# A change to a kernel

A Trainium2 kernel in Tile for eight cores. Each change is traced through the code before it is run; then its result is given, and at the end why.

## The inputs

From the reference program:

~~~python
D_MODEL = 1024
BATCH = 1
SEQ = 512
DEPTH = 2
D_MLSTM = D_MODEL
N_MLSTM_HEADS = 4
MLSTM_HEAD_DIM = D_MLSTM // N_MLSTM_HEADS
D_CONV = D_MODEL
N_CONV_GROUPS = 8
D_MIX = D_MLSTM + D_CONV
D_IN_PROJ = 2 * D_MLSTM + 2 * D_CONV
MLSTM_CONV_K = 4
CONFORMER_CONV_K = 31
CHUNK = 128
D_FF = 4 * D_MODEL
N_ADA = 6
EPS = 1e-6
kernel_name = "hybrid_mlstm_conformer_conv_sandwich_adaln"
_drawn_inputs = setup_float32
def setup_float32(seed: int = 0) -> dict:
    key = jax.random.key(0)
    ks = jax.random.split(key, 26)
    f32 = jnp.float32
    def nrm(k, shape, fan_in, scale=1.0):
        return jax.random.normal(k, shape, f32) * (scale * fan_in ** -0.5)
    def gain(k, shape):
        return 1.0 + 0.05 * jax.random.normal(k, shape, f32)
    def small(k, shape):
        return 0.02 * jax.random.normal(k, shape, f32)
    H = N_MLSTM_HEADS
    ig_bias = 0.1 * jax.random.normal(ks[24], (DEPTH, H), f32)
    fg_bias = jnp.linspace(3.0, 6.0, H, dtype=f32)[None, :] + 0.1 * jax.random.normal(ks[25], (DEPTH, H), f32)
    return {
        "x": jax.random.normal(ks[0], (BATCH, SEQ, D_MODEL), f32),
        "c": jax.random.normal(ks[1], (BATCH, D_MODEL), f32),
        "w_ada": nrm(ks[2], (DEPTH, D_MODEL, N_ADA * D_MODEL), D_MODEL, 0.5),
        "b_ada": small(ks[3], (DEPTH, N_ADA * D_MODEL)),
        "g_pre_mix": gain(ks[4], (DEPTH, D_MODEL)),
        "g_post_mix": gain(ks[5], (DEPTH, D_MODEL)),
        "g_pre_mlp": gain(ks[6], (DEPTH, D_MODEL)),
        "g_post_mlp": gain(ks[7], (DEPTH, D_MODEL)),
        "w_in": nrm(ks[8], (DEPTH, D_MODEL, D_IN_PROJ), D_MODEL),
        "w_conv_m": nrm(ks[9], (DEPTH, MLSTM_CONV_K, D_MLSTM), MLSTM_CONV_K),
        "b_conv_m": small(ks[10], (DEPTH, D_MLSTM)),
        "w_q": nrm(ks[11], (DEPTH, H, MLSTM_HEAD_DIM, MLSTM_HEAD_DIM), MLSTM_HEAD_DIM),
        "w_k": nrm(ks[12], (DEPTH, H, MLSTM_HEAD_DIM, MLSTM_HEAD_DIM), MLSTM_HEAD_DIM),
        "w_v": nrm(ks[13], (DEPTH, H, MLSTM_HEAD_DIM, MLSTM_HEAD_DIM), MLSTM_HEAD_DIM),
        "w_gates": nrm(ks[14], (DEPTH, 3 * D_MLSTM, 2 * H), 3 * D_MLSTM),
        "b_gates": jnp.concatenate([ig_bias, fg_bias], axis=-1),
        "g_mh": gain(ks[15], (DEPTH, D_MLSTM)),
        "w_dw": nrm(ks[16], (DEPTH, CONFORMER_CONV_K, D_CONV), CONFORMER_CONV_K),
        "b_dw": small(ks[17], (DEPTH, D_CONV)),
        "g_cn": gain(ks[18], (DEPTH, D_CONV)),
        "b_cn": small(ks[19], (DEPTH, D_CONV)),
        "w_out": nrm(ks[20], (DEPTH, D_MIX, D_MODEL), D_MIX),
        "w_ff1": nrm(ks[21], (DEPTH, D_MODEL, D_FF), D_MODEL),
        "w_ff2": nrm(ks[22], (DEPTH, D_FF, D_MODEL), D_FF),
    }
def setup_float32(seed=0):
    import zlib
    import numpy as np
    out = dict(_drawn_inputs(seed))
    spreads = {}
    factors = {'g_post_mlp': 2.709,
     'b_conv_m': 5.358,
     'g_mh': 15.881,
     'b_dw': 4.791,
     'g_cn': 12.353,
     'b_cn': 31.842,
     'g_post_mix': 2.725}
    for name, (base, spread) in spreads.items():
        noise = np.random.default_rng([zlib.crc32(name.encode()), seed]).standard_normal(out[name].shape)
        drawn = base * np.exp(spread * noise) if base else spread * noise
        out[name] = __import__('jax').numpy.asarray(drawn.astype(out[name].dtype))
    for name, factor in factors.items():
        out[name] = (out[name] * factor).astype(out[name].dtype)
    return out
def setup_inputs():
    return {k: jnp.asarray(v).astype(jnp.bfloat16) for k, v in setup_float32(0).items()}
~~~

## The kernel

This version passes the check below. Parts that the changes do not touch are left out, as marked.

~~~python
from concourse import mybir, bass
from concourse.kernels.custom_comms.mesh import (
    tile_mesh_allgather_device,
    tile_mesh_alltoall_device,
    tile_mesh_einops_device,
)
BF = mybir.dt.bfloat16
F32 = mybir.dt.float32
A = mybir.AluOpType
AF = mybir.ActivationFunctionType
AX = mybir.AxisListType
GROUPS = [list(range(8))]
EPS = 1e-6
DEPTH = 2
NH = 2
# ... lines 16 to 34 left out
P_DW, P_BDW, P_GCN, P_BCN, P_GMH, P_BCM, P_WCM = 0, 31, 32, 33, 34, 35, 37
P_GQM, P_GPF, P_GQF, P_ADA, P_GPM = 45, 53, 61, 69, 117
P_N = 125
def kernel(tc, ins, outs):
    nc = tc.nc
    out = outs[0]
    V, S, T, P = nc.vector, nc.scalar, nc.tensor, nc.gpsimd
# ... lines 42 to 44 left out
    with es:
        cst = es.enter_context(tc.sbuf_pool(name="cst", bufs=1))
        wk = es.enter_context(tc.sbuf_pool(name="wk", bufs=2))
        psp = es.enter_context(tc.psum_pool(name="ps", bufs=1))
        NSLOT = {"big": 4, "s": 2, "sm": 2}
        def pst(name, tag, dt=F32):
            return psp.tile([128, 512 if dt == F32 else 1024], dt, name=name, tag=tag, bufs=NSLOT[tag])
        LAT = 0.15
        free = {"PE": 0.0, "ACT": 0.0, "DVE": 0.0, "POOL": 0.0, "DMA": 0.0}
# ... lines 54 to 56 left out
        events = {}
        tasks = []
        cur = [None]
        class Task:
            def __init__(self, gen, prio, ready=None):
                self.gen, self.prio = gen, prio
                self.ready = ready if ready is not None else (cur[0].end + LAT if cur[0] else 0.0)
                self.end = self.ready
                self.req, self.last = None, None
                tasks.append(self)
            def advance(self):
                prev, cur[0] = cur[0], self
                try:
                    self.req = next(self.gen)
                except StopIteration:
                    self.req = None
                    tasks.remove(self)
                cur[0] = prev
        def emit(key):
            events[key] = cur[0].end
        def rel(tag):
            slots[tag].append(cur[0].end + LAT)
        def run():
            while tasks:
# ... lines 81 to 118 left out
                s0, t0_ = min(cands, key=lambda c: c[0])
                eng = t0_.req[0]
                same = [c for c in cands if c[1].req[0] == eng and c[0] <= s0 + 0.1]
                st, t = min(same, key=lambda c: (c[1].prio, c[0]))
                for tag in (t.req[2] if len(t.req) > 2 else ()):
                    slots[tag].sort()
                    slots[tag].pop(0)
                t.end = st + t.req[1]
                free[eng] = t.end
# ... lines 128 to 134 stand in the diff
            return wadaA[l][:, m:m + 8, :] if m < 16 else wadaB[l][:, m - 16:m - 8, :]
        wxm = [cst.tile([128, 8, 256], BF, name=f"wxm{l}") for l in range(DEPTH)]
        wzg = [cst.tile([128, 3, 8, 128], BF, name=f"wzg{l}") for l in range(DEPTH)]
        wqkv = [cst.tile([128, 3, 2, 256], BF, name=f"wqkv{l}") for l in range(DEPTH)]
        wo = [cst.tile([128, 2, 1024], BF, name=f"wo{l}") for l in range(DEPTH)]
# ... lines 140 to 145 stand in the diff
        xin = [cst.tile([128, 256], BF, name=f"xin{h}") for h in range(NH)]
# ... lines 147 to 159 stand in the diff
                nc.sync.dma_start(
# ... lines 161 to 166 stand in the diff
            if l:
                o.append((prowu[l][0:48, :], rows("b_ada", l)))
                o.append((prowu[l][48:56, :], rows("g_pre_mix", l)))
            o.append((t[P_WCM:P_WCM + 8, :], ins["w_conv_m"][l, :, :].rearrange("k (s c) -> k s c", c=128)))
            o.append((t[P_BCM:P_BCM + 2, :], ins["b_conv_m"][l, :].rearrange("(s c) -> s c", c=128)))
            o.append((t[P_DW:P_DW + 31, :], ins["w_dw"][l, :, :]))
            o.append((t[P_BDW:P_BDW + 1, :], ins["b_dw"][l:l + 1, :]))
# ... lines 174 to 182 stand in the diff
            return ins["w_in"][l, :, bass.ds(c0, n)].rearrange("(k p) c -> p k c", p=128)
        def gate_loads(l):
            gv = ins["w_gates"][l, :, :].rearrange("(x p h) g -> p x h g", p=128, h=4)
            o = [(wgr[l][:, 0:4, :], gv[:, 0:4, bass.ds(head, 1), :].rearrange("p x h g -> p x (h g)"))]
            for i in range(2):
                xo = 4 + sub if i == 0 else 5 - sub
                o.append((wgr[l][:, 4 + i, :], gv[:, bass.ds(xo, 1), bass.ds(head, 1), :].rearrange("p x h g -> p x (h g)")))
            return o
        def qkv_loads(l):
            wv = ins["w_v"][l, 0, :, :].rearrange("(s p) e -> p s e", p=128)
# ... lines 193 to 202 left out
        def ada_loads(l, m0, m1):
            return [(wada(l, m), ins["w_ada"][l, :, m * 128:(m + 8) * 128].rearrange("p (m c) -> p m c", c=128)) for m in range(m0, m1, 8)]
        def tail_loads(l):
            o = [(wo[l][:, 0, :], ins["w_out"][l, bass.ds(pid * 128, 128), :]),
                 (wo[l][:, 1, :], ins["w_out"][l, bass.ds(pid * 128 + 1024, 128), :])]
            f1 = ins["w_ff1"][l, :, :].rearrange("(k p) c -> p k c", p=128)
            f2 = ins["w_ff2"][l, :, :].rearrange("(k p) c -> p k c", p=128)
            o += [(wf1[l][:, k:k + 2, :], f1[:, k:k + 2, :]) for k in range(0, 8, 2)]
            o += [(wf2[l][:, k:k + 1, :], f2[:, k:k + 1, :]) for k in range(4)]
            return o
# ... lines 213 to 219 stand in the diff
        sync_dep = mybir.DependencyInfo(mybir.DependencyClass.Sync, mybir.DependencyReason.DATA)
        big = []
        est = 8.0
        for key, dst, src in plan:
            i = nc.sync.dma_start(out=dst, in_=src)
            n = 1
            for d in dst.shape:
                n *= d
# ... lines 228 to 235 stand in the diff
        onesb = cst.tile([128, 128], BF, name="onesb")
        V.memset(onesb[:], 1.0)
        idf = cst.tile([128, 128], F32, name="idf")
        P.affine_select(out=idf[:], in_=ones[:], pattern=[[-1, 128]], compare_op=A.is_equal, fill=0.0, base=0, channel_multiplier=1)
        sel = cst.tile([32, 4, 2, 128], BF, name="sel")
        def mk_sel(g):
            for j in range(2):
                P.affine_select(
                    out=sel[:, g, j, :].rearrange("s (t q a) -> s t q a", t=2, q=4),
                    in_=onesb[0:32, :].rearrange("s (t q a) -> s t q a", t=2, q=4),
                    pattern=[[0, 2], [-2, 4], [0, 16]], compare_op=A.is_equal, fill=0.0, base=-j - 8 * g, channel_multiplier=1,
# ... lines 247 to 249 left out
        idb = cst.tile([128, 128], BF, name="idb")
        V.tensor_copy(out=idb[:], in_=idf[:])
        epsc = cst.tile([128, 1], F32, name="epsc")
# ... lines 253 to 257 left out
        V.tensor_tensor(out=blk[:, :, 0, :], in0=idv[:, :, 0, :], in1=idv[:, :, 1, :], op=A.add)
        V.tensor_tensor(out=blk[:, :, 1, :], in0=idv[:, :, 2, :], in1=idv[:, :, 3, :], op=A.add)
        V.tensor_tensor(out=blk[:, :, 0, :], in0=blk[:, :, 0, :], in1=blk[:, :, 1, :], op=A.add)
        V.tensor_scalar(out=blk[:, :, 0, :], in0=blk[:, :, 0, :], scalar1=1.0 / 1024, scalar2=None, op0=A.mult)
# ... lines 262 to 264 left out
        c_e = cst.tile([128, 1], F32, name="c_e")
        S.activation(out=c_e[:], in_=c_sb[:], func=AF.Exp, scale=-1.0)
        V.tensor_scalar(out=c_e[:], in0=c_e[:], scalar1=1e30, scalar2=1.0, op0=A.min, op1=A.add)
        V.reciprocal(c_e[:], c_e[:])
# ... lines 269 to 291 stand in the diff
            yield "wait", f"par{l}"
            for s in range(2):
                yield "DVE", 0.35
                for k in range(4):
# ... lines 296 to 317 stand in the diff
            yield "DVE", 0.5
            wg16 = wk.tile([128, 6, 4, 2, 2], BF, name="wg16", tag="wg16")
            for e2 in range(2):
                V.tensor_scalar(
                    out=wg16[:, :, :, e2, :], in0=wgr[l][:].rearrange("p x (g h) -> p x h g", g=2),
                    scalar1=0.5, scalar2=None, op0=A.mult)
            for e2 in range(2):
                for t in range(2):
                    V.tensor_scalar(
                        out=b16[l][:].rearrange("p (h e) t g -> p h e t g", e=2)[:, :, e2, t, :],
                        in0=bgr[l][:].rearrange("p (g h) -> p h g", g=2),
                        scalar1=0.125, scalar2=None, op0=A.mult)
            wT = wk.tile([128, 3, 2, 256], BF, name="wT", tag="wT", bufs=1)
            for i in range(3):
                yield "PE", 0.25, ("big",)
                pt = pst("pt", "big", BF)
                for s in range(2):
                    for d in range(2):
                        T.transpose(pt[:, (s * 2 + d) * 128:(s * 2 + d + 1) * 128], wqkv[l][:, i, d, s * 128:(s + 1) * 128], idb[:])
                yield "ACT", 0.5
                S.copy(out=wT[:, i, :, :].rearrange("p s d -> p (s d)"), in_=pt[:, 0:512])
                rel("big")
            def rows16(x):
                return wg16[:, x, :, :, :].rearrange("p h e g -> p (h e g)")
            yield "PE", 0.3, ("sm",)
            pg = pst("pg", "sm")
            for d in range(2):
                n = 0
                for i in range(2):
                    for s in range(2):
                        T.matmul(pg[:, d * 16:(d + 1) * 16], lhsT=wT[:, i, s, d * 128:(d + 1) * 128], rhs=rows16(i * 2 + s), start=(n == 0), stop=(n == 3))
                        n += 1
            for d in range(2):
                for s in range(2):
                    T.matmul(pg[:, 32 + d * 16:32 + (d + 1) * 16], lhsT=wT[:, 2, s, d * 128:(d + 1) * 128], rhs=rows16(4 + s), start=(s == 0), stop=(s == 1))
            yield "DVE", 0.2
            V.tensor_copy(out=wgc[l][:].rearrange("p s g -> p (s g)"), in_=pg[:, 0:32])
            V.tensor_copy(out=wgm[l][:].rearrange("p s g -> p (s g)"), in_=pg[:, 32:64])
            rel("sm")
            emit(f"wg{l}")
        def ada(l, m0, m1, ld):
            n = (m1 - m0) * 8
            yield "wait", ld
            yield "PE", 0.06 * n, ("sm",)
            pa = pst("pa", "sm")
            for i in range(n):
                T.matmul(pa[:, i:i + 1], lhsT=wada(l, (m0 * 8 + i) // 8 * 8)[:, i % 8, :], rhs=c_act[:], start=True, stop=True)
# ... lines 365 to 367 left out
            rel("sm")
            every = wk.tile([128, 8, n], F32, name="ade", tag=f"ade{n}", bufs=1)
            yield "POOL", 0.3
            tile_mesh_allgather_device(tc, every[:], mine[:, 0:n], "R p f -> S p R f", replica_groups=GROUPS, stream="m")
# ... lines 372 to 382 stand in the diff
            kinds = []
            for m in range(m0, m1):
                c = slice((m - m0) * 8, (m - m0) * 8 + 8)
                w = "m" if m < 3 else "f"
                if m % 3 == 0:
                    kinds.append(("sh", w))
                elif m % 3 == 1:
                    kinds.append(("g", w))
                    V.scalar_tensor_tensor(out=mb[:, c], in0=mod[:, c], scalar=1.0, in1=pc(l, P_GPM if w == "m" else P_GPF, 8), op0=A.add, op1=A.mult)
# ... lines 392 to 395 left out
            pt = pst("pgt", "sm", BF)
            T.transpose(pt[0:n, 0:128], mb[:, 0:n], idb[:])
            yield "DVE", 0.2
            rw = cst.tile([32, 128], BF, name=f"rw{l}{m0}")
# ... lines 400 to 415 left out
        xs = [cst.tile([128, 256], F32, name=f"xs{h}") for h in range(NH)]
        msx = {}
        hT = {}
        def exchange(mb):
            yield "delay", 0.5
            yield "DMA", 2.9 * mb
            yield "delay", 0.5
        def h_send(h, l, which):
            yield "ACT", 0.3
            rsx = wk.tile([128, 1], F32, name="rsx", tag=f"rsx{h}")
            S.activation(out=rsx[:], in_=msx[h][:], func=AF.Ln, bias=epsc[:])
            S.activation(out=rsx[:], in_=rsx[:], func=AF.Exp, scale=-0.5)
            yield "wait", f"g{l}{which}"
            yield "DVE", 0.4
            hx = wk.tile([128, 256], BF, name="hx", tag=f"hx{h}")
            V.scalar_tensor_tensor(out=hx[:], in0=xs[h][:], scalar=rsx[:], in1=GX[l, which][:], op0=A.mult, op1=A.mult)
# ... lines 432 to 440 stand in the diff
            rel("sm")
            yield "POOL", 0.3
            ht = wk.tile([128, 8, 2, 2, 4, 16], BF, name="ht", tag=f"ht{h}", bufs=1)
            tile_mesh_allgather_device(tc, ht[:].rearrange("p r j t q a -> p r (j t q a)"), hs[:], "R p f -> S p R f", replica_groups=GROUPS, stream=f"h{h}")
            hT[h, l, which] = ht
# ... lines 446 to 458 stand in the diff
            yield "DVE", 0.1
            ms = wk.tile([128, 1], F32, name="ms", tag=f"ms{h}")
# ... lines 461 to 467 stand in the diff
            tile_mesh_einops_device(
                tc, yin[:], send[:].rearrange("p t c -> p (t c)"),
                rearrange="R (S a) (b c) -> S (b a) R c", sizes={"a": 16, "b": 8},
                replica_groups=GROUPS, stream=f"h{h}")
            yield from exchange(0.5)
            yield "wait", f"gt{l}{which}"
            yield "PE", 1.0, ("s",)
            py = pst("py", "s")
# ... lines 476 to 479 left out
            tt = wk.tile([128, 256], F32, name="tt", tag=f"tt{h}", bufs=1)
            V.tensor_tensor(out=tt[:], in0=py[:, 0:256], in1=GT[l, which][:], op=A.mult)
            yield "ACT", 0.36
            junk = wk.tile([128, 256], BF, name="junk", tag="junk")
            S.activation(out=junk[:], in_=py[:, 0:256], func=AF.Square, accum_out=st[:, 0:1])
            rel("s")
            n = 1
            if nxt is not None:
                n = 3
                yield "ACT", 0.4
                junk2 = wk.tile([128, 256], BF, name="junk2", tag="junk2")
                S.activation(out=junk2[:], in_=tt[:], func=AF.Square, accum_out=st[:, 2:3])
                junk3 = wk.tile([128, 256], BF, name="junk3", tag="junk3")
                V.scalar_tensor_tensor(out=junk3[:], in0=tt[:], scalar=2.0, in1=xs[h][:], op0=A.mult, op1=A.mult, accum_out=st[:, 1:2])
            yield "PE", 0.1, ("sm",)
            pr = pst("pr", "sm")
            T.matmul(pr[:, 0:n], lhsT=blkm, rhs=st[:, 0:n], start=True, stop=True)
            yield "ACT", 0.4
            rs = wk.tile([128, 1], F32, name="rs", tag=f"rs{h}")
            S.activation(out=rs[:], in_=pr[:, 0:1], func=AF.Ln, bias=epsc[:])
            S.activation(out=rs[:], in_=rs[:], func=AF.Exp, scale=-0.5)
            if nxt is not None:
                yield "DVE", 0.5
                v = wk.tile([128, 1], F32, name="v", tag=f"v{h}")
                V.tensor_scalar(out=v[:], in0=pr[:, 2:3], scalar1=rs[:], scalar2=pr[:, 1:2], op0=A.mult, op1=A.add)
                ms = wk.tile([128, 1], F32, name="ms", tag=f"ms{h}")
                V.scalar_tensor_tensor(out=ms[:], in0=v[:], scalar=rs[:], in1=msx[h][:], op0=A.mult, op1=A.add)
                V.tensor_scalar(out=ms[:], in0=ms[:], scalar1=0.0, scalar2=None, op0=A.max)
                msx[h] = ms
            rel("sm")
            if nxt is not None:
                free["DVE"] += 0.4
                V.scalar_tensor_tensor(out=xs[h][:], in0=tt[:], scalar=rs[:], in1=xs[h][:], op0=A.mult, op1=A.add)
                yield from h_send(h, *nxt)
            else:
                yield "DVE", 0.4
                xo = wk.tile([128, 256], BF, name="xo", tag="xo")
                V.scalar_tensor_tensor(out=xo[:], in0=tt[:], scalar=rs[:], in1=xs[h][:], op0=A.mult, op1=A.add)
                yield "POOL", 0.3
                xa = wk.tile([128, 8, 256], BF, name="xa", tag=f"yin{h}", bufs=1)
                tile_mesh_allgather_device(tc, xa[:], xo[:], "R p f -> S p R f", replica_groups=GROUPS, stream=f"h{h}")
                yield from exchange(0.5)
                for t in range(2):
                    for q in range(4):
# ... lines 524 to 526 left out
        def h_k(ht, kt):
            q, j = kt // 2, kt % 2
            return ht[:, :, j, :, q, :].rearrange("p r t a -> p t r a")
        def v3(ap):
            return ap.rearrange("p (t r a) -> p t r a", t=2, r=8)
# ... lines 532 to 541 stand in the diff
                yield "DVE", 0.2
                V.tensor_scalar(out=e[:], in0=e[:], scalar1=1e18, scalar2=None, op0=A.min)
            yield "ACT", 0.75
            S.activation(out=e[:], in_=e[:], func=AF.Ln, bias=onec[:])
            sg = wk.tile([128, 256], BF, name="sg", tag=f"sg{tagp}", bufs=1)
            S.activation(out=sg[:], in_=e[:], func=AF.Exp, scale=-1.0)
            rel(f"sge{h}")
            res.append(sg)
# ... lines 550 to 557 stand in the diff
            acol[l] = cst.tile([128, 4], F32, name=f"acol{l}")
        def matmul8(dst, w, ht, tag_first=()):
            for k in range(8):
                if k % 4 == 0:
                    yield ("PE", 0.47, tag_first) if k == 0 else ("PE", 0.47)
                T.matmul(v3(dst(k)), lhsT=w[:, k, :], rhs=h_k(ht, k), start=(k == 0), stop=(k == 7))
        def m_xm(h, l):
            t0 = h * 256
            yield "wait", f"ld_xm{l}"
            yield "wait", f"ht{h}{l}m"
            ht = hT[h, l, "m"]
# ... lines 569 to 575 left out
            def ev(m):
                dst = xmT[l][:, m, 3 + t0:3 + t0 + 256]
# ... lines 578 to 589 left out
        def m_conv4(h, l):
            t0 = h * 256
# ... lines 592 to 595 left out
            def silu(s):
# ... lines 597 to 601 left out
                res = []
# ... lines 603 to 614 left out
        def m_gates(h, l):
            t0 = h * 256
# ... lines 617 to 693 left out
            def wexp(sc):
                W = wk.tile([128, 256], BF, name="W", tag=f"W{h}{sc}", bufs=1)
                Ws[sc] = W
                bias = acol[l][:, sc:sc + 1]
# ... lines 698 to 728 left out
        def m_glu(h, l):
            t0 = h * 256
            yield "wait", f"ld_zg{l}"
            yield "wait", f"ht{h}{l}m"
            ht = hT[h, l, "m"]
# ... lines 734 to 740 left out
            def chain():
                res = []
# ... lines 743 to 753 left out
        def m_z(h, l):
            yield "wait", f"ld_zg{l}"
            yield "wait", f"ht{h}{l}m"
            ht = hT[h, l, "m"]
# ... lines 758 to 763 left out
            res = []
# ... lines 765 to 767 left out
        def m_v(h, l):
            t0 = h * 256
# ... lines 770 to 782 left out
        def m_qk(h, l):
            t0 = h * 256
# ... lines 785 to 806 left out
        def m_attn(h, l):
# ... lines 808 to 871 left out
            pt = pst("phn", "sm", BF)
            for t in range(2):
                T.transpose(pt[:, t * 128:(t + 1) * 128], hn[:, t, :], idb[:])
            yield "DVE", 0.4
            V.scalar_tensor_tensor(out=hm[:], in0=pt[:, 0:256], scalar=pc(l, P_GMH), in1=st_[h, "sgz"][:], op0=A.mult, op1=A.mult)
            rel("sm")
            emit(f"hm{h}{l}")
        def m_conv31(h, l):
            at, t0 = aT[l], h * 256
            yield "wait", f"d31{l}"
# ... lines 882 to 898 stand in the diff
                yield "ACT", 0.65
                rv = wk.tile([128, 256], F32, name="rv", tag=f"rv{h}", bufs=1)
# ... lines 901 to 916 stand in the diff
        def evac(ys, t, n, pw, key):
            if n == 0:
                yield "ACT", 0.48
                S.copy(out=ys[:, t, 0:512], in_=pw[:])
            else:
                yield "DVE", 0.6
                V.tensor_copy(out=ys[:, t, 512:1024], in_=pw[:])
            rel("big")
            emit(f"{key}{t}{n}")
# ... lines 926 to 930 left out
        def m_wout(h, l):
            yield "wait", f"ld_tail{l}"
            yield "wait", f"ao{h}{l}"
# ... lines 934 to 945 left out
        def m_ffn(h, l):
            yield "wait", f"ld_tail{l}"
            yield "wait", f"ht{h}{l}f"
            ht = hT[h, l, "f"]
# ... lines 950 to 967 left out
            for t in range(2):
                pws = {}
                for kk in ((0, 1, 2), (3,)) if t == 0 else ((0, 1, 2, 3),):
                    for n in range(2):
# ... lines 972 to 978 left out
                        if kk[-1] == 3:
                            Task(evac(ys, t, n, pws[n], f"ysf{h}{l}"), PR("red", h))
            Task(reduce_after(h, l, "f", ys, (l + 1, "m") if l + 1 < DEPTH else None), PR("red", h))
        o_ap = out[0, :, :] if len(out.shape) == 3 else out[:, :]
# ... lines 983 to 985 left out
            return PRIO[kind] + 0.5 * h
        meanb = cst.tile([128, 128], BF, name="meanb")
        cenb = cst.tile([128, 128], BF, name="cenb")
# ... lines 989 to 996 stand in the diff
            P.affine_select(out=trib[:], in_=onesb[:], pattern=[[1, 128]], compare_op=A.is_ge, fill=0.0, base=0, channel_multiplier=-1)
# ... lines 998 to 1003 stand in the diff
            if l:
                yield "wait", f"hm1{l - 1}"
                yield "wait", f"c31done1{l - 1}"
                yield "DVE", 0.3
            alloc_layer(l)
            for h in range(NH):
                for kind, f in (("xm", m_xm), ("conv4", m_conv4), ("gates", m_gates), ("glu", m_glu), ("z", m_z), ("v", m_v), ("qk", m_qk),
# ... lines 1011 to 1031 stand in the diff
~~~

## The check

Each version is built for the chip and then run in the instruction-level simulator with its race detector on. The run must end, and the outputs must be finite and agree with the reference within bounds. A version can fail by a data race, a semaphore race, a deadlock, NaN or inf, wrong values, a read of memory that it has not written, or a refusal by the build. The simulator fills memory that was never written with NaN and refuses most reads of bytes that still belong to an earlier tile. Tile gives a tile its slot at its first write; tiles of one tag take their slots in the order in which the code first writes them, while other ready work may be reordered; a deadlock over slots is found when the kernel is built.

## Change 1, to the kernel above

~~~diff
--- before.py
+++ after.py
@@ -128,7 +128,6 @@
                 t.ready = t.end + LAT
                 t.last = eng
                 t.advance()
-        S.preload_act_table_set("natural_log_exp_and_others")
         wadaA = [cst.tile([128, 16, 128], BF, name=f"wadaA{l}") for l in range(DEPTH)]
         wadaB = [cst.tile([128, 32, 128], BF, name=f"wadaB{l}", tag="wadaB") for l in range(DEPTH)]
         def wada(l, m):
@@ -140,6 +139,7 @@
         wf1 = [cst.tile([128, 8, 512], BF, name=f"wf1{l}") for l in range(DEPTH)]
         wf2 = [cst.tile([128, 4, 1024], BF, name=f"wf2{l}") for l in range(DEPTH)]
         prow = [cst.tile([128, 128], BF, name=f"prow{l}") for l in range(DEPTH)]
+        prowl = [cst.tile([128, 128], BF, name=f"prowl{l}") for l in range(DEPTH)]
         prowu = [cst.tile([128, 128], BF, name=f"prowu{l}") for l in range(DEPTH)]
         wgr = [cst.tile([128, 6, 8], BF, name=f"wgr{l}") for l in range(DEPTH)]
         bgr = [cst.tile([128, 8], BF, name=f"bgr{l}") for l in range(DEPTH)]
@@ -147,13 +147,13 @@
         c_sb = cst.tile([128, 1], BF, name="c_sb")
         def rows(name, l):
             return ins[name][l, :].rearrange("(m c) -> m c", c=128)
-        nc.scalar.dma_start(out=c_sb[:], in_=ins["c"][:, :].rearrange("o p -> p o"))
+        for m in (0, 8):
+            nc.scalar.dma_start(out=wadaA[0][:, m:m + 8, :], in_=ins["w_ada"][0, :, m * 128:(m + 8) * 128].rearrange("p (m c) -> p m c", c=128))
+        S.preload_act_table_set("natural_log_exp_and_others")
+        nc.sync.dma_start(out=c_sb[:], in_=ins["c"][:, :].rearrange("o p -> p o"))
         pid = nc.sync.partition_id()
         head = pid // 2
         sub = pid % 2
-        nc.sync.dma_start(out=wadaA[0][:], in_=ins["w_ada"][0, :, 0:2048].rearrange("p (m c) -> p m c", c=128))
-        nc.scalar.dma_start(out=prowu[0][0:48, :], in_=rows("b_ada", 0))
-        nc.scalar.dma_start(out=prowu[0][48:56, :], in_=rows("g_pre_mix", 0))
         x_ap = ins["x"][0, :, :].rearrange("(h t r a) (q c) -> h t r q a c", h=2, t=2, a=16, c=256)
         for h in range(NH):
             for t in range(2):
@@ -161,6 +161,10 @@
                     out=xin[h][t * 64:(t + 1) * 64, :],
                     in_=x_ap[h, t, bass.ds(pid, 1), :, :, :].rearrange("r q a c -> (r q) a c"),
                 )
+        nc.sync.dma_start(out=prowu[0][0:48, :], in_=rows("b_ada", 0))
+        nc.sync.dma_start(out=prowu[0][48:56, :], in_=rows("g_pre_mix", 0))
+        def params_late(l):
+            return [(prowl[l][8 * i:8 * i + 8, :], rows(nm, l)) for i, nm in enumerate(("g_post_mix", "g_pre_mlp", "g_post_mlp"))]
         def params_rest(l):
             t = prow[l]
             o = []
@@ -174,9 +178,6 @@
             o.append((t[P_GCN:P_GCN + 1, :], ins["g_cn"][l:l + 1, :]))
             o.append((t[P_BCN:P_BCN + 1, :], ins["b_cn"][l:l + 1, :]))
             o.append((t[P_GMH:P_GMH + 1, :], ins["g_mh"][l:l + 1, :]))
-            o.append((t[P_GQM:P_GQM + 8, :], rows("g_post_mix", l)))
-            o.append((t[P_GPF:P_GPF + 8, :], rows("g_pre_mlp", l)))
-            o.append((t[P_GQF:P_GQF + 8, :], rows("g_post_mlp", l)))
             o.append((bgr[l][:], ins["b_gates"][l:l + 1, :].to_broadcast([128, 8])))
             return o
         def win_cols(l, c0, n):
@@ -213,7 +214,7 @@
         plan = []
         for key, l, items in (
             [("xm0", 0, xm_loads(0)), ("par0", 0, params_rest(0) + gate_loads(0)), ("qkv0", 0, qkv_loads(0)), ("zg0", 0, zg_loads(0)),
-             ("ada0", 0, ada_loads(0, 16, 48)), ("tail0", 0, tail_loads(0)), ("par1", 1, params_rest(1) + gate_loads(1)),
+             ("ada0", 0, params_late(0) + ada_loads(0, 16, 48)), ("tail0", 0, tail_loads(0)), ("par1", 1, params_rest(1) + params_late(1) + gate_loads(1)),
              ("adaA1", 1, ada_loads(1, 0, 16)), ("xm1", 1, xm_loads(1)), ("qkv1", 1, qkv_loads(1)), ("zg1", 1, zg_loads(1)),
              ("ada1", 1, ada_loads(1, 16, 48)), ("tail1", 1, tail_loads(1))]):
             plan += [(key, d, sr) for d, sr in items]
@@ -228,8 +229,9 @@
             est += 0.03 + n * 2 / 270e3 * (2.0 if dst.shape[-1] == 128 and key.startswith("zg") else 1.0)
             events["ld_" + key] = est + 1.0
             if dst.shape[-1] >= 128 and len(dst.shape) > 2 or dst.shape[-1] >= 1024:
-                if len(big) >= 3:
-                    tc.add_manual_dep(i.ins, big[-3].ins.name, sync_dep, reason="pace")
+                lag = 2 if len(big) < 6 else 3
+                if len(big) >= lag:
+                    tc.add_manual_dep(i.ins, big[-lag].ins.name, sync_dep, reason="pace")
                 big.append(i)
         ones = cst.tile([128, 128], F32, name="ones")
         V.memset(ones[:], 1.0)
@@ -269,23 +271,30 @@
         c_act = cst.tile([128, 1], BF, name="c_act")
         V.tensor_tensor(out=c_act[:], in0=c_sb[:], in1=c_e[:], op=A.mult)
         par = [cst.tile([128, 128], F32, name=f"par{l}") for l in range(DEPTH)]
-        d31 = [cst.tile([128, 31, 128], BF, name=f"d31{l}", tag="d31") for l in range(DEPTH)]
+        dk = [cst.tile([128, 4, 8, 32], BF, name=f"dk{l}") for l in range(DEPTH)]
         d4 = [cst.tile([128, 8, 128], BF, name=f"d4{l}") for l in range(DEPTH)]
-        bdwc = [cst.tile([128, 1], F32, name=f"bdwc{l}") for l in range(DEPTH)]
+        nbcn = [cst.tile([128, 1], F32, name=f"nbcn{l}") for l in range(DEPTH)]
         wgc = [cst.tile([128, 2, 16], BF, name=f"wgc{l}") for l in range(DEPTH)]
         wgm = [cst.tile([128, 2, 16], BF, name=f"wgm{l}") for l in range(DEPTH)]
         b16 = [cst.tile([128, 8, 2, 2], F32, name=f"b16{l}") for l in range(DEPTH)]
         GX, SHR, GT = {}, {}, {}
-        def prep_params(l, urgent):
-            yield "wait", f"ld_par{l}" if l or not urgent else "start"
+        MOD0 = []
+        def prep_params(l, part):
+            src, n, dst, ld = {
+                "u": (prowu, 56, P_ADA, f"ld_par{l}" if l else "start"),
+                "": (prow, P_GQM, 0, f"ld_par{l}"),
+                "l": (prowl, 24, P_GQM, f"ld_par{l}" if l else "ld_ada0"),
+            }[part]
+            yield "wait", ld
             yield "PE", 0.07, ("sm",)
             pp = pst("pp", "sm", BF)
-            n, dst = (56, P_ADA) if urgent else (P_ADA, 0)
-            T.transpose(pp[:, 0:n], (prowu if urgent else prow)[l][0:n, :], idb[0:n, 0:n])
+            T.transpose(pp[:, 0:n], src[l][0:n, :], idb[0:n, 0:n])
             yield "DVE", 0.25
             V.tensor_copy(out=par[l][:, dst:dst + n], in_=pp[:, 0:n])
-            rel("sm")
-            emit(f"paru{l}" if urgent else f"par{l}")
+            if part == "":
+                V.tensor_scalar(out=nbcn[l][:], in0=par[l][:, P_BCN:P_BCN + 1], scalar1=-1.0, scalar2=None, op0=A.mult)
+            rel("sm")
+            emit(f"par{part}{l}")
         def pc(l, i, n=1):
             return par[l][:, i:i + n]
         def prep_conv4(l):
@@ -296,22 +305,26 @@
                     V.tensor_scalar(out=d4[l][:, s * 4 + k, :], in0=idb[:], scalar1=pc(l, P_WCM + k * 2 + s), scalar2=None, op0=A.mult)
             emit(f"d4{l}")
         def prep_conv31(l):
-            yield "wait", f"par{l}"
-            if l:
-                yield "wait", f"c31done1{l - 1}"
-            for k in range(0, 31, 3):
-                yield "DVE", 0.3
-                for kk in range(k, min(k + 3, 31)):
-                    V.tensor_scalar(out=d31[l][:, kk, :], in0=cenb[:], scalar1=pc(l, P_DW + kk), scalar2=None, op0=A.mult)
-            yield "DVE", 0.07
-            bb = wk.tile([128, 1], BF, name="bb", tag="bb")
-            V.tensor_copy(out=bb[:], in_=pc(l, P_BDW))
-            yield "PE", 0.05, ("sm",)
-            pb = pst("pb", "sm")
-            T.matmul(pb[:, 0:1], lhsT=cenb[:], rhs=bb[:], start=True, stop=True)
-            yield "DVE", 0.1
-            V.tensor_copy(out=bdwc[l][:], in_=pb[:, 0:1])
-            rel("sm")
+            yield "wait", f"ld_par{l}"
+            yield "wait", "consts"
+            yield "PE", 0.25, ("sm",)
+            pw = pst("pdk", "sm")
+            for g in range(4):
+                T.matmul(
+                    pw[:, g * 32:(g + 1) * 32],
+                    lhsT=prow[l][0:31, 32 * g:32 * g + 32].rearrange("k (c o) -> k c o", o=1).to_broadcast([31, 32, 4]),
+                    rhs=idb[0:31, 0:32], start=True, stop=True)
+            yield "DVE", 0.5
+            tm = wk.tile([128, 32, 4], F32, name="tm", tag="tm", bufs=1)
+            V.tensor_tensor(out=tm[:], in0=pw[:, 0:128].rearrange("p (x s) -> p x s", s=4), in1=smask[:].rearrange("p (o s) -> p o s", o=1).to_broadcast([128, 32, 4]), op=A.mult)
+            wc = wk.tile([128, 32], F32, name="wc", tag="wc", bufs=1)
+            V.tensor_reduce(out=wc[:], in_=tm[:], axis=AX.X, op=A.add)
+            rel("sm")
+            yield "DVE", 1.1
+            V.tensor_tensor(
+                out=dk[l][:].rearrange("p g j c -> p (g j) c"),
+                in0=wc[:].rearrange("p (x o) -> p x o", o=1).to_broadcast([128, 32, 32]),
+                in1=cmask[:].rearrange("p (o c) -> p o c", o=1).to_broadcast([128, 32, 32]), op=A.mult)
             emit(f"d31{l}")
         def prep_gates(l):
             yield "wait", f"ld_qkv{l}"
@@ -372,11 +385,17 @@
             yield "delay", 1.6
             yield "wait", f"paru{l}"
             if m0:
-                yield "wait", f"par{l}"
+                yield "wait", f"parl{l}"
             yield "DVE", 0.6
             mod = wk.tile([128, 32], F32, name="mod", tag="mod")
             V.tensor_reduce(out=mod[:, 0:n], in_=every[:].rearrange("p r f -> p f r"), axis=AX.X, op=A.add)
             V.tensor_tensor(out=mod[:, 0:n], in0=mod[:, 0:n], in1=pc(l, P_ADA + m0 * 8, n), op=A.add)
+            if l == 0 and m0 == 0:
+                yield "DVE", 0.12
+                V.scalar_tensor_tensor(out=mod[:, 8:16], in0=mod[:, 8:16], scalar=1.0, in1=pc(l, P_GPM, 8), op0=A.add, op1=A.mult)
+                MOD0.append(mod)
+                emit("mod0")
+                return
             yield "DVE", 0.5
             mb = wk.tile([128, 32], BF, name="mb", tag="mb")
             V.tensor_copy(out=mb[:, 0:n], in_=mod[:, 0:n])
@@ -432,9 +451,9 @@
             yield "PE", 0.3, ("sm",)
             rw, n, gi = SHR[l, which]
             pt = pst("pht", "sm")
+            T.matmul(pt[:, 0:256], lhsT=rw[0:n, :], rhs=sel[0:n, gi, :, :].rearrange("s j p -> s (j p)"), start=True, stop=False)
             for j in range(2):
-                T.matmul(pt[:, j * 128:(j + 1) * 128], lhsT=rw[0:n, :], rhs=sel[0:n, gi, j, :], start=True, stop=False)
-                T.matmul(pt[:, j * 128:(j + 1) * 128], lhsT=hx[:, j * 128:(j + 1) * 128], rhs=idb[:], start=False, stop=True)
+                T.matmul(pt[:, j * 128:(j + 1) * 128], lhsT=hx[:, j * 128:(j + 1) * 128], rhs=idb[:], start=False, stop=(j == 1))
             yield "ACT", 0.27
             hs = wk.tile([128, 256], BF, name="hs", tag=f"hs{h}")
             S.copy(out=hs[:], in_=pt[:, 0:256])
@@ -446,13 +465,11 @@
             yield from exchange(0.5)
             emit(f"ht{h}{l}{which}")
         def first_stat(h):
-            yield "delay", 6.5
+            yield "wait", "x"
             yield "ACT", 0.36
             junk = wk.tile([128, 256], BF, name="junk", tag="junk")
             ss = wk.tile([128, 1], F32, name="ss0", tag="ss0")
             S.activation(out=junk[:], in_=xin[h][:], func=AF.Square, accum_out=ss[:])
-            yield "DVE", 0.15
-            V.tensor_copy(out=xs[h][:], in_=xin[h][:])
             yield "PE", 0.1, ("sm",)
             pr = pst("pr", "sm")
             T.matmul(pr[:, 0:1], lhsT=blkm, rhs=ss[:], start=True, stop=True)
@@ -461,7 +478,37 @@
             V.tensor_copy(out=ms[:], in_=pr[:, 0:1])
             rel("sm")
             msx[h] = ms
-            yield from h_send(h, 0, "m")
+            yield "ACT", 0.3
+            rsx = wk.tile([128, 1], F32, name="rsx", tag=f"rsx{h}")
+            S.activation(out=rsx[:], in_=ms[:], func=AF.Ln, bias=epsc[:])
+            S.activation(out=rsx[:], in_=rsx[:], func=AF.Exp, scale=-0.5)
+            yield "DVE", 0.2
+            hx = wk.tile([128, 256], BF, name="hx", tag=f"hx{h}")
+            V.tensor_scalar(out=hx[:], in0=xin[h][:], scalar1=rsx[:], scalar2=None, op0=A.mult)
+            yield "PE", 0.13, ("sm",)
+            pt = pst("pht0", "sm", BF)
+            for j in range(2):
+                T.transpose(pt[:, j * 128:(j + 1) * 128], hx[:, j * 128:(j + 1) * 128], idb[:])
+            yield "ACT", 0.27
+            hs = wk.tile([128, 256], BF, name="hs", tag=f"hs{h}")
+            S.copy(out=hs[:], in_=pt[:, 0:256])
+            rel("sm")
+            yield "POOL", 0.3
+            ht = wk.tile([128, 8, 2, 2, 4, 16], BF, name="ht", tag=f"ht{h}", bufs=1)
+            tile_mesh_allgather_device(tc, ht[:].rearrange("p r j t q a -> p r (j t q a)"), hs[:], "R p f -> S p R f", replica_groups=GROUPS, stream=f"h{h}")
+            hT[h, 0, "m"] = ht
+            yield "DVE", 0.15
+            V.tensor_copy(out=xs[h][:], in_=xin[h][:])
+            yield from exchange(0.5)
+            yield "wait", "mod0"
+            mod = MOD0[0]
+            for kt in range(8):
+                if kt % 2 == 0:
+                    yield "DVE", 0.4
+                q, j = kt // 2, kt % 2
+                V.tensor_scalar(out=ht[:, :, j, :, q, :], in0=ht[:, :, j, :, q, :], scalar1=mod[:, 8 + kt:9 + kt], scalar2=mod[:, kt:kt + 1], op0=A.mult, op1=A.add)
+                if kt == 1:
+                    emit(f"ht{h}0m")
         def reduce_chain(h, l, which, send, nxt):
             yield "POOL", 0.3
             yin = wk.tile([128, 8, 256], BF, name="yin", tag=f"yin{h}", bufs=1)
@@ -532,10 +579,10 @@
         xmT, aT, kT, Vt = {}, {}, {}, {}
         nrun, Mprev, acol = {}, {}, {}
         st_ = {}
-        def sig_chain(src, h, tagp, res, clamp=True, rel_tag=None):
+        def sig_chain(src, h, tagp, res, clamp=True, rel_tag=None, bias=0.0):
             yield "ACT", 0.28, (f"sge{h}",)
             e = wk.tile([128, 256], F32, name="sge", tag=f"sge{h}", bufs=3)
-            S.activation(out=e[:], in_=src, func=AF.Exp, scale=-1.0)
+            S.activation(out=e[:], in_=src, func=AF.Exp, scale=-1.0, bias=bias)
             if rel_tag:
                 rel(rel_tag)
             if clamp:
@@ -550,8 +597,9 @@
         def alloc_layer(l):
             xmT[l] = cst.tile([128, 2, 3 + 512], BF, name=f"xmT{l}", tag="xmT")
             V.memset(xmT[l][:, :, 0:3], 0.0)
-            aT[l] = cst.tile([128, 30 + 512], BF, name=f"aT{l}", tag="aT")
+            aT[l] = cst.tile([128, 30 + 512 + 4], BF, name=f"aT{l}", tag="aT")
             V.memset(aT[l][:, 0:30], 0.0)
+            V.memset(aT[l][:, 30 + 512:], 0.0)
             kT[l] = cst.tile([128, 2, 512], BF, name=f"kT{l}", tag="kT")
             Vt[l] = cst.tile([128, 4, 258], BF, name=f"Vt{l}", tag="Vt")
             V.memset(Vt[l][:, :, 256:257], 1.0)
@@ -882,17 +930,31 @@
             if h:
                 yield "wait", f"aT0{l}"
             yield "wait", f"aT{h}{l}"
-            for k in range(31):
-                if k % 4 == 0:
-                    yield ("PE", 0.5, ("big",)) if k == 0 else ("PE", 0.5 if k < 28 else 0.35)
-                if k == 0:
+            yield "POOL", 0.6
+            rep = wk.tile([128, 4, 284], BF, name="rep", tag=f"rep{h}", bufs=1)
+            for g in range(4):
+                base = at[32 * g:32 * g + 32, t0:t0 + 284]
+                P.dma_start(out=rep[:, g, :], in_=bass.AP(base.tensor, base.offset, [base.ap[0], [1, 4], [1, 284]]))
+            yield "delay", 2.6
+            for j in range(8):
+                if j % 4 == 0:
+                    yield ("PE", 0.52, ("big",)) if j == 0 else ("PE", 0.52)
+                if j == 0:
                     pcv = pst("pcv", "big")
-                T.matmul(pcv[:, 0:256], lhsT=d31[l][:, k, :], rhs=at[:, t0 + k:t0 + k + 256], start=(k == 0), stop=(k == 30))
+                for g in range(4):
+                    T.matmul(pcv[32 * g:32 * g + 32, 0:256], lhsT=dk[l][:, g, j, :], rhs=rep[:, g, 4 * j:4 * j + 256], start=(j == 0), stop=(j == 7))
             emit(f"c31done{h}{l}")
             def post():
-                yield "ACT", 0.36
+                yield "ACT", 0.27
+                yb = wk.tile([128, 256], BF, name="yb", tag=f"yb{h}", bufs=1)
+                S.activation(out=yb[:], in_=pcv[:, 0:256], func=AF.Identity, bias=pc(l, P_BDW))
+                rel("big")
+                yield "PE", 0.13, ("big",)
+                pc2 = pst("pc2", "big")
+                T.matmul(pc2[:, 0:256], lhsT=cenb[:], rhs=yb[:], start=True, stop=True)
+                yield "ACT", 0.27
                 sq = wk.tile([128, 256], BF, name="sq", tag=f"sq{h}", bufs=1)
-                S.activation(out=sq[:], in_=pcv[:, 0:256], func=AF.Square, bias=bdwc[l][:])
+                S.activation(out=sq[:], in_=pc2[:, 0:256], func=AF.Square)
                 yield "PE", 0.13, ("sm",)
                 pvr = pst("pvr", "sm")
                 T.matmul(pvr[:, 0:256], lhsT=meanb[:], rhs=sq[:], start=True, stop=True)
@@ -901,16 +963,15 @@
                 S.activation(out=rv[:], in_=pvr[:, 0:256], func=AF.Ln, bias=epsc[:])
                 S.activation(out=rv[:], in_=rv[:], func=AF.Exp, scale=-0.5)
                 rel("sm")
-                yield "DVE", 0.7
+                yield "DVE", 0.4
                 an = wk.tile([128, 256], F32, name="an", tag=f"an{h}", bufs=1)
-                V.scalar_tensor_tensor(out=an[:], in0=pcv[:, 0:256], scalar=bdwc[l][:], in1=rv[:], op0=A.add, op1=A.mult)
-                V.tensor_scalar(out=an[:], in0=an[:], scalar1=pc(l, P_GCN), scalar2=pc(l, P_BCN), op0=A.mult, op1=A.add)
+                V.scalar_tensor_tensor(out=an[:], in0=pc2[:, 0:256], scalar=pc(l, P_GCN), in1=rv[:], op0=A.mult, op1=A.mult)
                 rel("big")
                 res = []
-                yield from sig_chain(an[:], h, f"a{h}", res)
-                yield "DVE", 0.34
+                yield from sig_chain(an[:], h, f"a{h}", res, bias=nbcn[l][:])
+                yield "DVE", 0.4
                 ao = wk.tile([128, 256], BF, name="ao", tag=f"ao{h}", bufs=1)
-                V.tensor_tensor(out=ao[:], in0=an[:], in1=res[0][:], op=A.mult)
+                V.scalar_tensor_tensor(out=ao[:], in0=an[:], scalar=pc(l, P_BCN), in1=res[0][:], op0=A.add, op1=A.mult)
                 st_[h, "ao"] = ao
                 emit(f"ao{h}{l}")
             Task(post(), PR("post", h))
@@ -989,8 +1050,10 @@
         trib = cst.tile([128, 128], BF, name="trib")
         mneg = cst.tile([128, 2, 128], F32, name="mneg")
         e0c = cst.tile([128, 1], F32, name="e0c")
+        cmask = cst.tile([128, 32], F32, name="cmask")
+        smask = cst.tile([128, 4], F32, name="smask")
         def late_consts():
-            yield "wait", "g0m"
+            yield "wait", "mod0"
             yield "DVE", 0.9
             V.memset(meanb[:], 1.0 / 128)
             V.tensor_scalar(out=cenb[:], in0=idf[:], scalar1=-1.0 / 128, scalar2=None, op0=A.add)
@@ -998,6 +1061,9 @@
             for t in range(2):
                 V.tensor_scalar(out=mneg[:, t, :], in0=trib[:], scalar1=-1e30, scalar2=1e30, op0=A.mult, op1=A.add)
             V.tensor_copy(out=e0c[:], in_=idf[:, 0:1])
+            V.tensor_reduce(out=cmask[:], in_=idf[:].rearrange("p (c s) -> p c s", s=4), axis=AX.X, op=A.add)
+            V.tensor_reduce(out=smask[:], in_=idf[:].rearrange("p (c s) -> p s c", s=4), axis=AX.X, op=A.add)
+            emit("consts")
             mk_sel(2)
             mk_sel(3)
         def layer(l):
@@ -1011,21 +1077,23 @@
                                 ("S", m_attn), ("conv31", m_conv31), ("wout", m_wout), ("ffn", m_ffn)):
                     Task(f(h, l), PR(kind, h))
         events["start"] = 3.0
-        events["adaA0"] = 4.3
+        events["adaA0"] = 4.0
+        events["x"] = 4.0
         with tc.manual_schedule(engines={ET.PE, ET.Activation, ET.DVE, ET.SP}):
             Task(ada(0, 0, 2, "adaA0"), 0)
-            Task(prep_params(0, True), 0)
+            Task(prep_params(0, "u"), 0)
             Task(first_stat(0), 0)
             Task(first_stat(1), 0.5)
             Task(late_consts(), 5)
-            Task(prep_params(0, False), 1)
+            Task(prep_params(0, ""), 1)
             Task(prep_conv4(0), 1.5)
             Task(prep_gates(0), 3)
             Task(prep_conv31(0), 3)
+            Task(prep_params(0, "l"), 3.4)
             Task(ada(0, 2, 6, "ld_ada0"), 3.5)
             for l in range(DEPTH):
                 Task(layer(l), 0)
-            for f in (prep_params(1, True), prep_params(1, False), prep_conv4(1), prep_gates(1), prep_conv31(1),
+            for f in (prep_params(1, "u"), prep_params(1, ""), prep_params(1, "l"), prep_conv4(1), prep_gates(1), prep_conv31(1),
                       ada(1, 0, 2, "ld_adaA1"), ada(1, 2, 6, "ld_ada1")):
                 Task(f, 5)
             run()
~~~

### Trace

1. Hunks in order.
 - `S.preload_act_table_set` moves below two ACT-queue loads of `wadaA[0]`; `c_sb` moves to SP.
 - New `prowl` (24 rows per layer) takes the three late gains.
 - `params_late`, `plan` and the `lag` pacing change.
 - `d31`, `bdwc` go; `dk`, `nbcn`, `MOD0` come; `prep_params` has three parts.
 - `prep_conv31` builds `dk` from one PSUM tile.
 - `ada(0,0,2)` returns early after `mod0`.
 - `h_send` writes its shift by one 256-column matmul.
 - `first_stat` gathers unmodulated rows, then scales `ht` in place.
 - `sig_chain` takes `bias`; `aT` widens to 546 columns.
 - `m_conv31` uses `rep`, four column tiles and `pc2`.
 - `cmask`, `smask`, `consts`, and the start events change.

2. Parameter rows. `prow` is now transposed over `[0:45]`: taps 0..30, 31 to 34, `P_BCM` 35..36, `P_WCM` 37..44, all still loaded. `prowl` rows 0..23 land at `dst = P_GQM`, columns 45..68, which are `P_GQM`, `P_GPF`, `P_GQF` in the order of `enumerate`. `prowu` gives 69..124. For layer 0 the late part waits on `ld_ada0`, the key under which `params_late(0)` is planned; for layer 1 on `ld_par1`. `ada` with `m0` nonzero waits on `parl{l}`, emitted by `emit(f"par{part}{l}")`. Names and columns agree.

3. Removed `g0m`. Who still waits for it? `late_consts` now waits `mod0`; `h_send` is reached only with `nxt`, so with `(0,"f")` or `(1,"m")`, and `first_stat` no longer calls it. No printed waiter remains. `mod` has tag "mod" with two buffers; its third user is `ada(1,0,2)`, gated by `ld_adaA1`, well after the scaling. This is harmless.

4. `h_send` PSUM. The first matmul covers columns 0..255 with `start=True`; both hx matmuls follow with `start=False`. One clear, then adds where bits are set. The Trainium skill's PSUM page says exactly that of `first_mm`, and says `last_mm` changes nothing, so `stop=(j == 1)` is no numerical issue.

5. `dk` arithmetic. `lhsT` is `prow[0:31, 32g..32g+31]` with each column repeated 4 times, so output partition p = 4c+s; `rhs=idb[0:31, 0:32]`. Result `pw[4c+s, 32g+n]` = tap n of channel 32g+c for n ≤ 30, and exactly 0 for n = 31. `smask[p,s]` is 1 where p%4 = s, so `wc[p, 8g+j]` = tap 4j+s. `cmask[p,c]` is 1 where p//4 = c. Tap 31 (j=7, s=3) has weight 0. Two facts matter later: its weight is zero, and its operand is still multiplied.

6. Column tiles. The outputs `pcv[32*g:32*g+32, 0:256]` sit in four quadrants of one bank; each quadrant gets its own `start` at j=0 and seven adds. Zero regions are per bank and quadrant, so g=1's start leaves g=0's bits alone. K=128 in every case, so there are no different row tiles. `rep[:, g, 4j:4j+256]` at j=7 is 28..283, inside 284.

7. Normalisation. `yb` = conv + `P_BDW`, then `cenb` subtracts the mean, the same as the old centred weights with `bdwc`. `an` = pc2·gcn·rv; `exp(-an - bcn)` through `bias=nbcn`; then `(an + bcn)*sigmoid`. `nbcn` is written in part "" before `par{l}` is emitted. The algebra is consistent.

8. `rep` source range. `bass.AP(base.tensor, base.offset, [base.ap[0], [1, 4], [1, 284]])` reads, for shift s and column i, `at[32g+c, t0+s+i]`. The later dims step elements inside a partition, and repeated source bytes are allowed for a DMA. Shape [32,4,284] against [128,284] matches in element order. Top index: t0+3+283 = t0+286. For h=1, t0=256: 542, inside 546 and cleared by `V.memset(aT[l][:, 30 + 512:], 0.0)`.

9. The same for h=0: the top index is 286. `alloc_layer` writes 0..29 and 542..545. Half 0 holds tokens 0..255 at 30..285. So column 286 is token 256, written by half 1. Does half 0 wait for that? The lines are `if h: yield "wait", f"aT0{l}"` and `yield "wait", f"aT{h}{l}"`: for h=0 only `aT0{l}`. Nothing printed asks for `aT1{l}`. The old tap loop reached t0+30+255 = 285, so this extra column is new.

10. Which is traced first, the `rep` DMA of half 0 or half 1's write to `aT`? `layer` creates both tasks, with `PR` adding 0.5 to half 1. Both GLU tasks are gated by `ld_zg0`; its estimate is about 8 + 2 + 0.7 + 1.5 + 5.8 + 1 = 19. Both `ht` halves are there by about 13. Half 0's GLU then goes first on PE, and half 1's comes roughly two units behind. `conv31` of half 0 asks for POOL as soon as `aT00` is emitted, provided `d3100` work is done; `prep_conv31` depends only on `ld_par0` and `consts`, around 12 to 15. So the DMA is traced before half 1 writes column 286. Then there is no earlier writer of column 286; Tile makes half 1's later write wait for the DMA instead. The scheduler and GLU bodies are partly left out, so this order is likely rather than shown.

11. Consequence. In layer 0 those bytes are fresh, hence NaN. Their place in `rep` is `rep[4c+3, g, 283]`, read at j=7 as moving column 255. The weight is 0 from step 5, but the column is still read, and a version can fail by a read of memory that it has not written. In layer 1 the slot is the earlier `aT` tile's, which would be a refused read.

12. In-place scaling. `emit(f"ht{h}0m")` stands at `kt == 1`, while `ht` parts 2..7 are rewritten later. A consumer whose k=6,7 matmuls are traced before the last `V.tensor_scalar` reads unmodulated data, and Tile keeps that order. For half 0, four DVE steps from about 10.1 end near 11.7 to 12.3; xm starts near 11.1 after `ld_xm0` and asks for k=4..7 near 11.6. It is tight; lines 81 to 118 decide. This is a possible wrong value, not a certain one.

13. Weighing. The column-286 read by half 0 is the strongest fault, met in layer 0 whenever its DMA is traced ahead of half 1's GLU write, which the priorities favour. The early `ht` event is second and would give finite errors. A pass requires half 1's GLU to be traced first and the scaling to stay ahead. The forecast is NaN from the unwritten column.

Verdict before the run: it produces NaN or inf (chance of passing: 24 in 100).

### Result

The version was refused by the build.

~~~text
AssertionError: matmul: the stationary operand (lhsT) lowers to [[128, 31], [1, 32], [0, 4]], which must be a [K, M] pattern with exactly one free dimension (got 3 dims including the partition dim); slice or rearrange lhsT so its free dims merge (the compiler back end: "RHS AP can only have one free dimension")
~~~

## Trying a fix

The message is about a stationary operand of 31 partitions at a step of 128 elements, then 32 columns at step 1, then 4 repeats at step 0. Only `prep_conv31`, which the change rewrote, has it: `prow[l][0:31, 32 * g:32 * g + 32]` with `.to_broadcast([31, 32, 4])`. The product 32 x 4 = 128 is a legal M, but steps 1 and 0 cannot merge into one free dimension. Step 5 checked the values of this operand, not its pattern. The repair can supply 128 adjacent columns in the order 4c + s. A VectorE copy into an SBUF tile may read the repeat, and the four matmuls then take 128 contiguous elements each. Repeating on the output side is impossible, since output partitions come from these columns. The other changed stationary operands, `dk[l][:, g, j, :]`, `cenb`, `rw`, the `hx` slices and `src[l][0:n, :]` in `prep_params`, have one free dimension.

~~~diff
--- before.py
+++ after.py
@@ -308,4 +308,7 @@
             yield "wait", f"ld_par{l}"
             yield "wait", "consts"
+            yield "DVE", 0.6
+            px = wk.tile([128, 128, 4], BF, name="px", tag="px", bufs=1)
+            V.tensor_copy(out=px[0:31, :, :], in_=prow[l][0:31, :].rearrange("k (c o) -> k c o", o=1).to_broadcast([31, 128, 4]))
             yield "PE", 0.25, ("sm",)
             pw = pst("pdk", "sm")
@@ -313,5 +316,5 @@
                 T.matmul(
                     pw[:, g * 32:(g + 1) * 32],
-                    lhsT=prow[l][0:31, 32 * g:32 * g + 32].rearrange("k (c o) -> k c o", o=1).to_broadcast([31, 32, 4]),
+                    lhsT=px[0:31, 32 * g:32 * g + 32, :].rearrange("k c o -> k (c o)"),
                     rhs=idb[0:31, 0:32], start=True, stop=True)
             yield "DVE", 0.5
~~~

In `px` the steps are 4 and 1 with a count of 4, so each slice merges to 128 elements at step 1, holding the same bf16 taps. It adds 1 KiB per partition, while the removed `d31` freed more than `dk` takes. The refusal hid the faults of steps 9 to 12: half 0 may read column 286 of `aT` before anything wrote it, and `ht` is announced early. The first makes another failure the likelier outcome. Chance of passing: 32 in 100.

The patched version was refused by the build.

~~~text
ValueError: Not enough space for pool "wk" with 91.5 kb per partition, max_allocated=0 in MemoryType.SB. There was 90.46875 kb per partition left
Pool allocated at kernel.py:47
~~~

### A second try, on top of the first

The stationary pattern no longer stops the build; a shortage that it hid now shows. Pool `wk` asks for 91.5 kb where 90.46875 are left. The first patch's `px` takes 128 x 4 x 2 = 1024 bytes of that, and without it 90.5 kb still exceeds the rest by 32 bytes, so the change was itself too large. The repair has to supply 1056 bytes. `px` per `g` needs 256 bytes and `tm` needs 512, both written and read within one scheduling block, so they can take the 512-byte slots of the write-only `junk3` and `junk2`. No task can interleave there, so slots cannot deadlock. That returns 1024 + 512 bytes. As this is the last try, the faults of steps 9 to 12 are closed too: column 286 is cleared, and `ht` is announced at `kt == 7`.

~~~diff
--- before.py
+++ after.py
@@ -308,16 +308,15 @@
             yield "wait", f"ld_par{l}"
             yield "wait", "consts"
-            yield "DVE", 0.6
-            px = wk.tile([128, 128, 4], BF, name="px", tag="px", bufs=1)
-            V.tensor_copy(out=px[0:31, :, :], in_=prow[l][0:31, :].rearrange("k (c o) -> k c o", o=1).to_broadcast([31, 128, 4]))
-            yield "PE", 0.25, ("sm",)
+            yield "PE", 0.8, ("sm",)
             pw = pst("pdk", "sm")
             for g in range(4):
+                px = wk.tile([128, 32, 4], BF, name="px", tag="junk3")
+                V.tensor_copy(out=px[0:31, :, :], in_=prow[l][0:31, 32 * g:32 * g + 32].rearrange("k (c o) -> k c o", o=1).to_broadcast([31, 32, 4]))
                 T.matmul(
                     pw[:, g * 32:(g + 1) * 32],
-                    lhsT=px[0:31, 32 * g:32 * g + 32, :].rearrange("k c o -> k (c o)"),
+                    lhsT=px[0:31, :, :].rearrange("k c o -> k (c o)"),
                     rhs=idb[0:31, 0:32], start=True, stop=True)
             yield "DVE", 0.5
-            tm = wk.tile([128, 32, 4], F32, name="tm", tag="tm", bufs=1)
+            tm = wk.tile([128, 32, 4], F32, name="tm", tag="junk2")
             V.tensor_tensor(out=tm[:], in0=pw[:, 0:128].rearrange("p (x s) -> p x s", s=4), in1=smask[:].rearrange("p (o s) -> p o s", o=1).to_broadcast([128, 32, 4]), op=A.mult)
             wc = wk.tile([128, 32], F32, name="wc", tag="wc", bufs=1)
@@ -511,5 +510,5 @@
                 q, j = kt // 2, kt % 2
                 V.tensor_scalar(out=ht[:, :, j, :, q, :], in0=ht[:, :, j, :, q, :], scalar1=mod[:, 8 + kt:9 + kt], scalar2=mod[:, kt:kt + 1], op0=A.mult, op1=A.add)
-                if kt == 1:
+                if kt == 7:
                     emit(f"ht{h}0m")
         def reduce_chain(h, l, which, send, nxt):
@@ -604,4 +603,5 @@
             V.memset(aT[l][:, 0:30], 0.0)
             V.memset(aT[l][:, 30 + 512:], 0.0)
+            V.memset(aT[l][:, 30 + 256:30 + 257], 0.0)
             kT[l] = cst.tile([128, 2, 512], BF, name=f"kT{l}", tag="kT")
             Vt[l] = cst.tile([128, 4, 258], BF, name=f"Vt{l}", tag="Vt")
~~~

Without the tags `px` and `tm`, `wk` should need 90.0 kb, under the 90.46875 left. Half 0 then multiplies its zero weight by a cleared or finite column 286, and every scaling of `ht` is traced before its readers. The new risks are another waiter or builder rule that the refusals hid, such as the hand-built source of the `rep` DMA, and a slot order that shifts with the later event. A pass is somewhat likelier than not. Chance of passing: 60 in 100.

The patched version passed the check.

The pass confirms that the copied operand is accepted and that `wk` fits; the patched version was not run on a chip. The patch cures both refusals. It gives up the start of `m_xm` beside the later `ht` scalings, and `px` and `tm` now queue for slots with `junk3` and `junk2`. The clearing of column 286 and the move of the `ht` event were never run apart, so neither is shown to be needed. No other printed `lhsT` has a broadcast to mend.

## Why change 1 failed

The first refusal rests on a rule that its message states: a stationary operand has exactly one free dimension. Two free dimensions merge only if the outer step equals the inner step times its count, and 0 × 4 is not 1. The builder asserts when this matmul is traced, before any simulation. Before the change the taps entered as `scalar1=pc(l, P_DW + kk)` of a `V.tensor_scalar`, and the convolution's `lhsT` was the plain slice `d31[l][:, k, :]`.

The second refusal rests on another rule: a pool reserves, for each tag, its largest tile times its buffers, whether or not the tiles are alive together, and the sum must fit in what the other pools leave. The change added `rep`, two tags of 4 × 284 × 2 = 2272 bytes, and with them `yb`, `tm` and `wc` to `wk`. The kernel before it fitted without these. Sharing a tag costs no space where the new tile is no larger than the slot.

On a chip. The build refuses this version, so no program exists and nothing reaches a chip.

The trace in hindsight. Step 5 worked out the values of the repeated columns and did not ask whether a matmul accepts that pattern as `lhsT`; it is the only printed `lhsT` with a broadcast. No step added up the space; step 1 names `rep` among the new tiles, but not `yb`, `tm` or `wc`. Step 13 therefore weighed only run-time faults, forecast NaN, and left out two refusals, neither of which depends on the order in which the tasks are traced.

Steps 8 and 9 recount correctly: half 0's `rep` reaches column 3 + 283 = 286, which `alloc_layer` left unwritten. That read was not run, and the order in step 10 on which it rests stays likely only; the event that step 10 calls `d3100` is `d310` in layer 0. Step 3's list of `h_send` calls also leaves out `(1, "f")`, since `m_ffn` waits for `ht{h}{l}f` in layer 1 too, but its conclusion about `g0m` stands.

The patched version clears column 286 by `V.memset(aT[l][:, 30 + 256:30 + 257], 0.0)` and announces `ht` after the last scaling, so neither the unwritten read nor the early event of step 12 can arise in it.

To carry over. When a change builds a matmul's stationary operand from a view, write out its step and count pairs and check that the free dimensions merge into one; a `to_broadcast` inner dimension of step 0 behind a dimension of step 1 does not, and the build refuses it. Then add up the bytes of every tile that the change, or its repair, brings to a pool.
